# A change to a kernel

A Trainium2 kernel in raw Bass. Each change is traced through the code before it is run; then its result is given, and at the end why.

## The inputs

From the reference program:

~~~python
D_MODEL = 1024
BATCH = 1
SEQ = 512
DEPTH = 1
SSD_EXPAND = 2
D_INNER = SSD_EXPAND * D_MODEL
SSD_HEAD_DIM = 64
SSD_HEADS = D_INNER // SSD_HEAD_DIM
SSD_GROUPS = 8
SSD_STATE = 128
SSD_CONV = 5
SSD_CHUNK = 128
CONV_DIM = D_INNER + 2 * SSD_GROUPS * SSD_STATE
ATTN_HEAD_DIM = 64
ATTN_Q_HEADS = D_MODEL // ATTN_HEAD_DIM
ATTN_KV_HEADS = 4
ATTN_WIDTH = ATTN_Q_HEADS * ATTN_HEAD_DIM
KV_WIDTH = ATTN_KV_HEADS * ATTN_HEAD_DIM
WINDOW = 128
BLOCK = 128
N_BUCKETS = 32
MAX_DISTANCE = 128
D_FF = 4 * D_MODEL
EPS = 1e-6
IN_SPLITS = (D_INNER, CONV_DIM, 2 * SSD_HEADS, ATTN_WIDTH, KV_WIDTH, KV_WIDTH, 2 * D_MODEL)
N_IN = sum(IN_SPLITS)
N_MEM = 256
MIX_WIDTH = D_MODEL
M_HEADS = 4
M_WIDTH = MIX_WIDTH // 2
M_DV = M_WIDTH // M_HEADS
M_DK = M_DV // 2
CONV_K = 4
CHUNK = 64
F_BIAS_LO = 3.0
F_BIAS_HI = 6.0
A_HEADS = 4
A_DV = 128
A_WIDTH = A_HEADS * A_DV
Q_LORA = 256
KV_LORA = 128
NOPE_DIM = 128
ROPE_DIM = 64
A_QK = NOPE_DIM + ROPE_DIM
ROPE_THETA = 10000.0
X_HEADS = 4
def setup_inputs(seed=0):
    out = dict(first_inputs(seed))
    for name, value in second_inputs(seed + 1).items():
        if name != "x":
            out[name + "_2"] = value
    return out
def setup_inputs(seed=0):
    import zlib
    import numpy as np
    out = dict(_drawn_inputs(seed))
    spreads = {}
    factors = {'d_skip': 2.787,
     'attn_sink': 8.0,
     'norm_mix_g_2': 4.614,
     'conv_b_2': 7.895,
     'b_igate_2': 64.0,
     'm_out_g_2': 8.0,
     'cq_norm_g_2': 8.0,
     'ckv_norm_g_2': 6.325,
     'qk_norm_q_2': 8.0,
     'qk_norm_k_2': 8.0,
     'a_out_g_2': 7.409,
     'norm_x_g_2': 8.0,
     'norm_mem_g_2': 8.0,
     'xq_norm_g_2': 8.0,
     'xk_norm_g_2': 8.0,
     'norm_ffn_g_2': 4.51}
    for name, (base, spread) in spreads.items():
        noise = np.random.default_rng([zlib.crc32(name.encode()), seed]).standard_normal(out[name].shape)
        drawn = base * np.exp(spread * noise) if base else spread * noise
        out[name] = __import__('jax').numpy.asarray(drawn.astype(out[name].dtype))
    for name, factor in factors.items():
        out[name] = (out[name] * factor).astype(out[name].dtype)
    return out
~~~

## The kernel

This version passes the check below. Parts that the changes do not touch are left out, as marked.

~~~python
from contextlib import ExitStack
import numpy as np
import concourse.bass as bass
from concourse import mybir
F32 = mybir.dt.float32
F32R = mybir.dt.float32r
I32 = mybir.dt.int32
ALU = mybir.AluOpType
ACT = mybir.ActivationFunctionType
AX = mybir.AxisListType
P = 128
S = 512
T = S // P
D = 1024
DB = D // P
# ... lines 16 to 30 left out
M_HEADS, M_DV, M_DK = 4, 128, 64
CONV2 = 4
IF0, CQ0, CKV0, KR0, IN2 = 1536, 1544, 1800, 1928, 1992
A_HEADS, NOPE, ROPE, A_DV = 4, 128, 64, 128
A_QK = NOPE + ROPE
# ... lines 36 to 38 left out
def build_program(nc, io, out):
    ctx = ExitStack()
    with ctx:
# ... lines 42 to 53 left out
        with nc.sbuf_tensor("a_free_hi", [P, 16, S], F32) as a_free_hi, nc.sbuf_tensor("a_free_lo", [P, 16, S], F32) as a_free_lo:
# ... lines 55 to 59 left out
        banks = [ctx.enter_context(nc.psum_tensor(f"bank{i}", [P, 512], F32)) for i in range(8)]
        ident = sb("ident", [P, P])
# ... lines 62 to 76 left out
        def A(off, n):
            return arena[:, off:off + n]
# ... lines 79 to 89 left out
        def colv(name, i=0, n=1, p0=0, p1=P):
            c = col_at[name] + i
            return cols[p0:p1, c:c + n]
# ... lines 93 to 169 left out
        class Linear:
            made = []
            panels = blocks = 0
            def __init__(self, n, kb, w, offs, src):
                self.n, self.kb, self.w, self.offs, self.src = n, kb, w, offs, src
                self.parts = 1
                self.pieces = None
                self.p0, self.b0, self.nb = Linear.panels, Linear.blocks, len(offs)
                Linear.panels += n
                Linear.blocks += n * len(offs)
                Linear.made.append(self)
# ... lines 181 to 183 left out
        w_in2 = rows_of(io["w_in_2"][0])
        def column_panels(w, c0, n, width=256):
            return lambda i: w[:, :, bass.ds(i * width + c0, width)]
# ... lines 187 to 198 left out
        L_ssd = []
        for g in range(GROUPS):
            L_ssd.append((pair(B0 + g * STATE, C0 + g * STATE, STATE),
                          Linear(1, DB, 256, [0, 128], column_panels(w_in, XBC0 + g * 256, 1)),
                          Linear(1, DB, 256, [0, 128], column_panels(w_in, g * 256, 1))))
        L_gate_ssd = Linear(4, DB, 256, [0, 128], column_panels(w_in, GATE0, 4))
        L_ssd_out = tall(io["w_ssd_out"][0], 0, D)
        L_attn, L_gate_attn = [], []
        def gate_panel(b):
            return Linear(1, DB, P, [0], column_panels(w_in, GATE0 + D + b * P, 1, P))
        for g in range(KV_HEADS):
            L_attn.append((Linear(1, DB, 256, [0, 128], column_panels(w_in, Q0 + g * 256, 1)),
                           pair(K0 + g * 64, V0 + g * 64, 64)))
            Linear.blocks += 1
# ... lines 213 to 218 left out
        def mlp_linears(w1, w2):
            w1v = rows_of(w1)
            out = []
            for half in range(2):
                out.append((Linear(8, DB, 256, [0, 128], column_panels(w1v, half * 2048, 8)),
                            tall(w2, half * 16, D)))
            return out
# ... lines 226 to 239 stand in the diff
        L_gate_m.append(Linear(1, DB, 256, [0, 128], column_panels(w_in2, 1280, 1)))
        L_out2 = full(io["w_out_2"][0], D)
        L_kvx = full(io["wkv_x_2"][0], D)
        L_qx = full(io["wq_x_2"][0], 512)
        wo_x = rows_of(io["wo_x_2"][0])
        L_ox = Linear(2, 4, 512, [0, 128, 256, 384], column_panels(wo_x, 0, 2, 512))
# ... lines 246 to 248 left out
        split_ready = sem("split_ready")
        acc_ready = sem("acc_ready")
        acc_free = sem("acc_free")
# ... lines 252 to 283 left out
        def pe_panel(pe, L, i, j0, X, koff=0, ntok=S, only=None, ready=None, ks=None):
            xh, xl = X
            idx = L.p0 + i
            slot = (L.p0 + j0) % 2
            ks = ks or range(L.kb)
            if ks[0] == 0:
                pe.wait_ge(split_ready, idx + 1)
            for j, off in enumerate(L.offs):
                if only is not None and j != only:
                    continue
                blk = L.b0 + i * L.nb + j
                bank = banks[(L.b0 + j0 * L.nb + j) % 4]
                if (not isinstance(blk, int) or blk >= 4) and ks[0] == 0:
                    pe.wait_ge(acc_free, blk - 3)
                for k in ks:
                    c = k * L.w + off
                    wh, wl = w_hi[:, slot, c:c + P], w_lo[:, slot, c:c + P]
                    if ready and j == j0 == 0:
                        pe.wait_ge(*ready(k))
                    for n, (a, b) in enumerate(((wh, xh), (wh, xl), (wl, xh))):
                        mm = pe.matmul(bank[:, 0:ntok], a, b[:, koff + k, 0:ntok],
                                       start=(k == 0 and n == 0), stop=(k == L.kb - 1 and n == 2))
                if ks[-1] == L.kb - 1:
                    mm.then_inc(acc_ready, 1)
        def pe_panel_rows(pe, L, i, X, ready, koff=0):
# ... lines 309 to 311 left out
            pe.wait_ge(split_ready, L.p0 + i + 1)
# ... lines 313 to 329 left out
        def pe_panel_tokens(pe, L, i, j0, X, only=None, width=None):
            xh, xl = X
            slot = (L.p0 + j0) % 2
            width = width or L.w
            pe.wait_ge(split_ready, L.p0 + i + 1)
            for j in range(T // 2):
                if only is not None and j != only:
                    continue
                blk = L.b0 + i * L.nb + j
                pe.wait_ge(acc_free, blk - 3)
                for t in range(2):
                    tok = slice((2 * j + t) * P, (2 * j + t + 1) * P)
                    for k in range(L.kb):
                        wh, wl = (w[:, slot, k * width:(k + 1) * width] for w in (w_hi, w_lo))
                        for n, (a, b) in enumerate(((xh, wh), (xl, wh), (xh, wl))):
                            mm = pe.matmul(banks[blk % 4][:, t * width:(t + 1) * width], a[:, k, tok], b,
                                           start=(k == 0 and n == 0), stop=(k == L.kb - 1 and n == 2))
                mm.then_inc(acc_ready, 1)
        def pe_linear(pe, L, X, koff=0, ntok=S, ready=None):
# ... lines 349 to 357 left out
        def acc(L, b, p0=0, p1=P, n=S):
# ... lines 359 to 366 left out
        h_x = (h_hi, h_lo)
        a_x = (a_hi, a_lo)
        a_upper_x = (a_hi[:, 8:16, :], a_lo[:, 8:16, :])
        tp_ready, tp_hi, tp_free = sem("tp_ready"), sem("tp_hi"), sem("tp_free")
        tp_n = {"pe": 0, "act": 0, "dve": 0}
        def pe_to_features(pe, src, tiles, nb, ring=banks[4:8], ready=None, first=0):
            for b in range(first, nb):
# ... lines 374 to 377 left out
                if b >= len(ring):
                    pe.wait_ge(tp_free, n + 1 - len(ring))
# ... lines 380 to 382 left out
        def act_to_features(act, dst, d0, nb, gain, tiles, ring=banks[4:8], first=0):
            for b in range(first, nb):
                n = tp_n["act"]
                tp_n["act"] += 1
                act.wait_ge(tp_ready, n + 1)
                scale = gain(b) if gain else 1.0
                act.activation(dst[0][:, d0 + b, 0:tiles * P], ring[b % len(ring)][:, 0:tiles * P], ACT.Copy,
                               scale=scale).then_inc(tp_hi, 1)
        def dve_to_features(dve, dst, d0, nb, gain, tiles, ring=banks[4:8], first=0):
            for b in range(first, nb):
# ... lines 393 to 402 left out
                ins.then_inc(tp_free, 1)
# ... lines 404 to 417 left out
        def dve_row_stats(dve, n, width, per=1):
# ... lines 419 to 425 left out
            dve.tensor_scalar(var[:, 0:n], src, 1.0 / width, EPS, ALU.mult, ALU.add).then_inc(rs_var, 1)
# ... lines 427 to 471 left out
        def root_act(act):
            nx_n["root"] += 1
            act.wait_ge(nx_sum, nx_n["root"])
            act.activation(nstat, banks[4][:, 0:T], ACT.Sqrt, scale=1.0 / D, bias=eps_col).then_inc(nx_root, 1)
# ... lines 476 to 489 left out
        def unscaled_act(act, gain, ready, dst=h_x, slow=False):
            for b in range(DB):
                act.wait_ge(*ready(b))
                act.activation(dst[0][:, b, :], xT[:, b, :], ACT.Copy, scale=colv(gain, b)).then_inc(nx_hi, 1)
# ... lines 494 to 502 left out
        def unscaled_dve(dve, gain, b, dst=h_x):
            dve.wait_ge(nx_hi, nx_n["hd"] + 1)
            nx_n["hd"] += 1
            dve.scalar_tensor_tensor(dst[1][:, b, :], xT[:, b, :], colv(gain, b), dst[0][:, b, :].bitcast(F32), ALU.mult, ALU.subtract).then_inc(nx_lo, 1)
# ... lines 507 to 532 left out
        def post_dve(dve, post_gain, gain):
            root_dve(dve)
            for b in range(DB + 2):
                if b < DB:
                    dve.scalar_tensor_tensor(YA[:, b, :], YA[:, b, :], colv(post_gain, b), NROW[:], ALU.mult, ALU.mult).then_inc(nx_post, 1)
# ... lines 538 to 554 left out
        def start_scale_act(act):
            act.wait_ge(x_rstd, 1)
            for t in range(2, T):
                act.activation(XIN[:, t, :], XIN[:, t, :], ACT.Copy, scale=rstd[:, t:t + 1]).then_inc(x_scaled, 1)
# ... lines 559 to 585 left out
        def act_evac(act, L, dst):
            for b in range(L.n * L.nb):
                act.wait_ge(acc_ready, L.b0 + b + 1)
                act.activation(dst(b), acc(L, b), ACT.Copy).then_inc(acc_free, 1)
# ... lines 590 to 616 left out
        def dt_stage_act(act):
            act.wait_ge(acc_ready, L_dt.b0 + 1)
            act.activation(dtT[0:64, :], acc(L_dt, 0, 0, 64), ACT.Copy).then_inc(acc_free, 1)
            act.activation(tmps[7][:, 0:64], colv("a_log", 0, 64), ACT.Exp).then_inc(dt_act, 1)
            act.wait_ge(dt_dve, 1)
            act.activation(tmps[2], tmps[1], ACT.Exp).then_inc(dt_act, 1)
# ... lines 623 to 625 left out
            act.activation(OUTD, banks[5][:, 0:256], ACT.Exp).then_inc(dt_act, 1)
            act.activation(STW, banks[5][:, 256:512], ACT.Exp).then_inc(dt_act, 1)
# ... lines 628 to 703 left out
        def conv_center_act(act, g, b):
# ... lines 705 to 707 left out
            act.activation(PB[g % 2][:, b, :], acc(L, j), ACT.Identity, scale=colv(f"conv_w{CONV // 2}", cb),
                           bias=colv("conv_b", cb)).then_inc(conv_raw, 1)
# ... lines 710 to 734 left out
        TOK = ((0, 4), (2, 7), (3, 5))
        def tok_pe(pe, g, which):
            for n in which:
                b, bank = TOK[n]
# ... lines 739 to 746 left out
        def tok_act(act, g, which):
            x_ = XTOK[g % 2]
            dsts = (btok, x_[:, :, 0:128], x_[:, :, 128:256])
            for n in which:
                b, bank = TOK[n]
                act.wait_ge(gt_ready, 3 * g + n + 1)
                act.activation(dsts[n], banks[bank][:].rearrange(t_f, t=T), ACT.Copy).then_inc(gt_done, 1)
# ... lines 754 to 806 left out
        def chunk_out_pe(pe, g, c):
# ... lines 808 to 811 left out
            if c == 0:
                pe.wait_ge(tp_free, tp_n["pe"])
# ... lines 814 to 823 left out
        def chunk_act(act, g, c):
# ... lines 825 to 828 left out
            act.activation(EX, banks[4][:], ACT.Exp).then_inc(df_exp, 1)
# ... lines 830 to 866 left out
        def chunk_out_dve(dve, g, c):
# ... lines 868 to 873 left out
            dve.wait_ge(acc_free, L_ssd[g][2].b0 + 2)
# ... lines 875 to 911 left out
        def gate_act(act, L, b, dst, c0):
            act.wait_ge(acc_ready, L.b0 + b + 1)
            act.activation(dst, acc(L, b), ACT.Sigmoid, bias=colv("b_gate", c0 + b)).then_inc(acc_free, 1)
# ... lines 915 to 920 left out
        def ssd_block_pe(pe, g, b):
            if g < GROUPS:
                L, j = ssd_block(L_ssd[g], b)
                (pe_panel if b < 4 else pe_panel_tokens)(pe, L, 0, 0, h_x, only=j)
            else:
                pe_panel(pe, L_gate_ssd, b // 2, b // 2, h_x, only=b % 2)
        def ssd_stage_pe(pe):
# ... lines 928 to 938 left out
                        pe.wait_ge(st_done, 3 * g + 3)
                        gnorm_pe(pe, g - 1)
                    for b in PE_BLOCKS[c]:
                        ssd_block_pe(pe, g + 1, b)
                    chunk_out_pe(pe, g, c)
            for b in range(6, DB):
# ... lines 945 to 951 stand in the diff
            act.wait_ge(raw_landed[slot], landed_at(L.p0 + i))
            act.wait_ge(acc_ready, last_block(L.p0 + i - 2))
            act.activation(w_hi[:, slot, 0:size], raw[:, slot, 0:size], ACT.Copy).then_inc(high_by_act, 1)
        def ssd_stage_act(act):
            for b in range(4):
                conv_center_act(act, 0, b)
# ... lines 958 to 961 left out
            for g in range(GROUPS):
                conv_act(act, g, 5)
                tok_act(act, g, (0, 1))
                if g + 1 < GROUPS:
                    split_high_act(act, L_ssd[g + 1][1])
                tok_act(act, g, (2,))
                preload(act, ACT.Sqrt if g else ACT.Exp)
                if g:
                    gnorm_act(act, g - 1)
                for c in range(T):
                    chunk_act(act, g, c)
                    if g + 1 < GROUPS and c == 0:
                        split_high_act(act, L_ssd[g + 1][2])
# ... lines 975 to 1028 left out
        def ssd_out_act(act):
# ... lines 1030 to 1032 left out
            for b in range(DB):
                act.wait_ge(mt_ready, b + 1)
                act.activation(MEMT[:, b, :], banks[4 + b % 4][:, 0:N_MEM], ACT.Copy, scale=colv("norm_mem", b)).then_inc(mt_read, 1)
# ... lines 1036 to 1101 left out
        def attn_act(act, units, mem, hooks=None):
            n0 = at_base["act"]
            at_base["act"] += len(units)
            def probs(u):
# ... lines 1106 to 1110 left out
                act.activation(L, L, ACT.Exp, scale=-1.0, bias=stat[:, s:s + 1], accum_out=stat[:, s + 1:s + 2]).then_inc(at_p, 1)
            def copy(u):
# ... lines 1113 to 1117 left out
                act.activation(mem[1][n % 2][:, 0:w["n"]], turn_bank[:, 0:w["n"]], ACT.Copy).then_inc(at_c, 1)
# ... lines 1119 to 1167 left out
        def bias_act(act):
            act.wait_ge(br_ready, 1)
            act.activation(bias_row[0:16, :], banks[7][0:16, :], ACT.Copy, scale=8.0).then_inc(br_done, 1)
# ... lines 1171 to 1212 left out
        def window_pe(pe):
# ... lines 1214 to 1217 left out
            def parts(u, L, b=0):
# ... lines 1219 to 1233 left out
        def window_q_act(act, g, b):
            L = L_attn[g][0]
            act.wait_ge(acc_ready, L.b0 + b + 1)
            for i, rows in enumerate(HALVES):
                act.activation(QS[g % 2][rows, 2 * b + i, :], acc(L, b)[rows], ACT.Copy).then_inc(wq_hi, 1)
# ... lines 1239 to 1246 left out
        def window_kv_act(act, g):
# ... lines 1248 to 1251 left out
            act.activation(VT[64:128, :], acc(L, 0, 64, 128), ACT.Copy).then_inc(wk_hi, 1)
# ... lines 1253 to 1259 left out
        def window_v_act(act, g):
            L = L_attn[g][1]
            act.wait_ge(acc_ready, L.b0 + 2)
            act.activation(VTOK[g % 2], acc(L, 1)[:, 0:256].rearrange("p (t f) -> p t f", t=T), ACT.Copy).then_inc(acc_free, 1)
# ... lines 1264 to 1331 left out
        def mix_act(act):
            for b in range(DB):
                act.wait_ge(mixed, b + 1)
                act.activation(a_hi[:, 8 + b, :], YS[:, b, :], ACT.Copy).then_inc(mix_hi, 1)
# ... lines 1336 to 1339 left out
            for t in range(T):
                act.dma_start(colv("pos", t).bitcast(I32), io["positions_2"][0, t * P:(t + 1) * P].rearrange("(p o) -> p o", o=1)).then_inc(pos_loaded, 16)
            preload(act, ACT.Sqrt)
            for b in range(DB):
                act.wait_ge(acc_ready, L_o.b0 + b + 1)
                act.activation(YA[:, b, :], acc(L_o, b), ACT.Copy).then_inc(acc_free, 1)
# ... lines 1346 to 1348 left out
        def mix_dve(dve):
            def low(b):
# ... lines 1351 to 1385 left out
        def mlp_act(act, k):
            for half in range(2):
                L1, L2 = L_mlp[k][half]
                def high(b):
                    act.wait_ge(acc_free, L1.b0 + b + 1)
                    act.activation(a_hi[:, b, :], SQR[b % 2], ACT.Copy).then_inc(ml_hi, 1)
# ... lines 1392 to 1410 left out
        def mlp_dve(dve, k):
            for half in range(2):
                L1, L2 = L_mlp[k][half]
                n0 = 32 * k + 16 * half
                def low(b):
# ... lines 1416 to 1440 left out
        def split_act(act, src, d, n=S):
            sp_n["act"] += 1
            act.activation(a_hi[:, d, 0:n], src, ACT.Copy).then_inc(sp_hi, 1)
        def split_dve(dve, src, d, n=S):
            sp_n["dve"] += 1
            dve.wait_ge(sp_hi, sp_n["dve"])
            dve.tensor_tensor(a_lo[:, d, 0:n], src, a_hi[:, d, 0:n].bitcast(F32), ALU.subtract).then_inc(sp_lo, 1)
        def flat(t, b0, n):
            return t[:, b0:b0 + n, :].rearrange("p b s -> p (b s)")
        QM = A(0, 1024).rearrange("p (b s) -> p b s", b=2)
# ... lines 1451 to 1457 stand in the diff
        VM = A(4864, T * 5 * 129).rearrange("p (t h f) -> p t h f", t=T, h=5)
        OM = A(7444, 2048).rearrange("p (t f) -> p t f", t=T)
        CONV_IN = [a_free_hi[:, b, :] for b in (13, 14, 5, 6)]
        GCOL = small[:, 72:88].rearrange("p (t h) -> p t h", t=T)
        NCOL = small[:, 88:104].rearrange("p (t h) -> p t h", t=T)
        EOFF = (0, 512, 896, 1152)
        EWS = [EW, flat(a_free_hi, 8, 3)]
# ... lines 1465 to 1467 left out
        AQ, BQ = (a_free_hi[:, 11, 256 * i:256 * (i + 1)].rearrange("p (t f) -> p t f", t=T) for i in range(2))
        AK, BK = (w.rearrange("p (t f) -> p t f", t=T) for w in (A(4096, 256), a_free_hi[:, 4, 0:256]))
        CQT = A(7444, 1024).rearrange("p (t f) -> p t f", t=T)
        CKT = A(8468, 768).rearrange("p (t f) -> p t f", t=T)
        KX = a_free_hi[:, 15, 0:256].rearrange("p (t f) -> p t f", t=T)
        KR2 = a_free_hi[:, 12, :].rearrange("p (t f) -> p t f", t=T)
        TURNED = [A(o, 256).rearrange("p (h f) -> p h f", h=A_HEADS) for o in (4096, 9492)]
        QT = [flat(t, 0, 3)[:, 768 * i:768 * (i + 1)] for t in (a_free_hi, a_free_lo) for i in range(2)]
        RT = [A(3072 + 256 * t, 256) for t in range(T)]
        KT = [RING[0], RING[1], a_free_lo[:, 3, :], a_free_hi[:, 15, :]]
        SQUARES = [a_free_hi[:, 3, :], a_free_hi[:, 12, :]]
        K_SQUARES = [a_free_hi[:, b, 256 * i:256 * (i + 1)].rearrange("p (h f) -> p h f", h=2) for b in (3, 12) for i in range(2)]
        VL = flat(a_free_lo, 11, 4).rearrange("p (h t f) -> p h t f", h=A_HEADS, t=T)
        QN, KN = a_free_hi[:, 4:8, :], a_free_lo[:, 4:8, :]
        QR, KR = a_free_hi[:, 13:15, :], a_free_lo[:, 15, :]
# ... lines 1483 to 1486 left out
        ml = {k: sem("ms_" + k) for k in ("gates", "rows", "conv", "uc", "qk", "act", "dve", "pe", "arg", "exp", "w", "num", "out", "bc", "head", "ss", "root")}
        lt = {k: sem("lt_" + k) for k in ("ang", "sin", "table", "ss", "root", "inverse", "low", "kr", "red", "qn", "k", "kn", "turn", "kept")}
# ... lines 1489 to 1513 left out
        def rope_tables_act(act):
            act.wait_ge(lt["ang"], 1)
            k, c = A(2176, 128), A(2304, 128)
            for dst, src, sign in ((SINM, k, -1.0), (SINP, k, 1.0), (COS, c, 1.0)):
                act.activation(dst.rearrange("p t f -> p (t f)"), src, ACT.Sin, scale=sign).then_inc(lt["sin"], 1)
# ... lines 1519 to 1559 left out
        def conv_act2(act, b):
            act.wait_ge(ml["conv"], b + 1)
            act.activation(RING[b % 2], RING[b % 2], ACT.Silu).then_inc(ml["uc"], 1)
            act.wait_ge(ml["uc"], b + 1)
            split_act(act, RING[b % 2], b)
        def gates_in_act(act):
            act.wait_ge(acc_ready, L_if.b0 + 1)
            act.activation(GATE_ROWS, acc(L_if, 0, 0, 2 * M_HEADS), ACT.Copy).then_inc(acc_free, 1)
        def gates_dve(dve):
            r2, e, u, lnu, d1, m, lf = GATE_PARTS
            f = GATES[:, :, M_HEADS:2 * M_HEADS]
            dve.wait_ge(ml["gates"], 1)
            for t in range(T):
                ins = dve.scalar_tensor_tensor(GATES[:, t, :], banks[4][:, 8 * t:8 * t + 8], nstat[:, t:t + 1], colv("if_bias", 0, 8), ALU.mult, ALU.add)
            dve_link(ins)
            dve.scalar_tensor_tensor(r2, f, -1.0, f, ALU.mult, ALU.min).then_inc(ml["dve"], 1)
            dve.wait_ge(ml["act"], 1)
            dve.tensor_scalar(u, e, 1.0, None, ALU.add).then_inc(ml["dve"], 1)
            dve.wait_ge(ml["dve"], 2)
            dve.wait_ge(ml["act"], 2)
            softplus_tail(dve, e, u, lnu, d1, m, e)
            dve.scalar_tensor_tensor(lf, f, 0.0, e, ALU.min, ALU.subtract).then_inc(ml["dve"], 1)
        def gate_rows_dve(dve):
            r2, r3, r4, r5 = ROW
            dve.wait_ge(ml["rows"], 1)
            zero = cmask[0:4, 0:1].broadcast_to([4, S])
            dve_link(dve.tensor_tensor_scan(r4, banks[5][0:4, :], zero, 0.0, ALU.add, ALU.add))
            dve_link(dve.tensor_tensor(r2, banks[6][0:4, :], r4, ALU.subtract))
            dve_link(dve.tensor_tensor_scan(r3, r2, r2, 0.0, ALU.max, ALU.max))
            dve_link(dve.tensor_tensor(r5, r4, r3, ALU.add))
            dve_link(dve.tensor_scalar(r3, r3, -1.0, None, ALU.mult))
            dve.drain().then_inc(ml["dve"], 1)
        def gates_act(act):
            r2, e, u, lnu = GATE_PARTS[0:4]
            act.wait_ge(ml["dve"], 1)
            act.activation(e, r2, ACT.Exp).then_inc(ml["act"], 1)
            act.wait_ge(ml["dve"], 2)
            act.activation(lnu, u, ACT.Ln).then_inc(ml["act"], 1)
        def tokens_act(act, L, i, dst, func=ACT.Copy, width=None, only=None):
            width = width or L.w
            for j in range(T // 2):
                if only is not None and j != only:
                    continue
                act.wait_ge(acc_ready, L.b0 + i * L.nb + j + 1)
                for t in range(2):
                    row = 2 * j + t
                    out_ = dst(row)
                    src = acc(L, i * L.nb + j)[:, t * width:(t + 1) * width]
                    if len(out_.shape) == 3:
                        src = src.rearrange("p (h f) -> p h f", h=out_.shape[1])
                    ins = act.activation(out_, src, func, scale=nstat[:, row:row + 1])
                ins.then_inc(acc_free, 1)
        def cq_act(act, j):
# ... lines 1613 to 1625 stand in the diff
                ins = act.activation(lstat[:, c:c + T], lstat[:, c:c + T], ACT.Sqrt, scale=1.0 / n, bias=eps_col)
            ins.then_inc(lt["root"], 1)
        def low_rank_scale_act(act):
            act.wait_ge(lt["inverse"], 1)
            for t in range(T):
                act.activation(CQT[:, t, :], CQT[:, t, :], ACT.Copy, scale=lstat[:, t:t + 1])
            for t in range(T):
                ins = act.activation(CKT[:, t, 0:128], CKT[:, t, 0:128], ACT.Copy, scale=lstat[:, 4 + t:5 + t])
            ins.then_inc(lt["low"], 1)
        def low_rank_dve(dve):
# ... lines 1636 to 1638 left out
            dve_link(dve.tensor_tensor(KX, CKT[:, :, 128:192], lstat[:, 8:12].unsqueeze(2).broadcast_to([P, T, ROPE]), ALU.mult))
            dve.wait_ge(lt["table"], 8)
            rotate_dve(dve, KX, TURNED[1], AK, BK, [KR2[:, :, 0:64], KR2[:, :, 64:128]]).then_inc(lt["kr"], 1)
        def q_block_act(act, i):
            t, j = i // 2, i % 2
            bank = acc(L_uq, i, 0, P, 384)
            act.wait_ge(acc_ready, L_uq.b0 + i + 1)
            act.activation(QT[t][:, j * 384:(j + 1) * 384], bank, ACT.Copy)
            if i >= 2:
                act.wait_ge(lt["red"], i - 1)
            act.activation(SQUARES[i % 2][:, 0:384], bank, ACT.Square).then_inc(acc_free, 1)
        def q_root_act(act, t):
            act.wait_ge(lt["red"], 2 * t + 2)
            c = 12 + 8 * t
            act.activation(lstat[:, c:c + 4], lstat[:, c:c + 4], ACT.Sqrt, scale=1.0 / NOPE, bias=eps_col)
            act.activation(lstat[:, c + 4:c + 8], lstat[:, c + 4:c + 8], ACT.Sqrt, scale=1.0 / ROPE, bias=eps_col).then_inc(lt["root"], 1)
        def q_sums_dve(dve, i):
            t, j = i // 2, i % 2
            c = 12 + 8 * t + 2 * j
            dve.wait_ge(acc_free, L_uq.b0 + i + 1)
            sq = SQUARES[i % 2][:, 0:384].rearrange("p (h f) -> p h f", h=2)
            dve.tensor_reduce(lstat[:, c:c + 2], sq[:, :, 0:NOPE], AX.X, ALU.add)
            dve.tensor_reduce(lstat[:, c + 4:c + 6], sq[:, :, NOPE:A_QK], AX.X, ALU.add).then_inc(lt["red"], 1)
        def q_norm_dve(dve, t):
            c = 12 + 8 * t
            q = QT[t].rearrange("p (h f) -> p h f", h=A_HEADS)
            dve.wait_ge(lt["root"], t + 2)
            dve_link(dve.reciprocal(lstat[:, c:c + 8], lstat[:, c:c + 8]))
            dve.tensor_tensor(q[:, :, 0:NOPE], q[:, :, 0:NOPE], lstat[:, c:c + 4].unsqueeze(2).broadcast_to([P, A_HEADS, NOPE]), ALU.mult)
            dve_link(dve.tensor_tensor(TURNED[0], q[:, :, NOPE:A_QK], lstat[:, c + 4:c + 8].unsqueeze(2).broadcast_to([P, A_HEADS, ROPE]), ALU.mult))
            if t == 0:
                dve.wait_ge(ml["pe"], 1)
            tables = (w[:, t:t + 1, :].broadcast_to([P, A_HEADS, ROPE]) for w in (AQ, BQ))
            rotate_dve(dve, TURNED[0], TURNED[1], *tables, [RT[t].rearrange("p (h f) -> p h f", h=A_HEADS)]).then_inc(lt["qn"], 1)
        def k_block_act(act, i):
            t, j = i // 2, i % 2
            kv = acc(L_ukv, i).rearrange("p (h f) -> p h f", h=2)
            act.wait_ge(acc_ready, L_ukv.b0 + i + 1)
            act.activation(KT[t][:, j * 256:(j + 1) * 256].rearrange("p (h f) -> p h f", h=2), kv[:, :, 0:NOPE], ACT.Copy)
            act.activation(VL[:, 2 * j:2 * j + 2, t, :], kv[:, :, NOPE:256], ACT.Copy)
            act.wait_ge(lt["red"], 2 * T + max(i - 3, 0))
            act.activation(K_SQUARES[i % 4], kv[:, :, 0:NOPE], ACT.Square).then_inc(acc_free, 1)
        def k_sums_dve(dve, i):
            t, j = i // 2, i % 2
            c = 44 + 4 * t + 2 * j
            dve.wait_ge(acc_free, L_ukv.b0 + i + 1)
            dve.tensor_reduce(lstat[:, c:c + 2], K_SQUARES[i % 4], AX.X, ALU.add).then_inc(lt["red"], 1)
        def k_root_act(act):
            act.wait_ge(lt["red"], 4 * T)
            act.activation(lstat[:, 44:60], lstat[:, 44:60], ACT.Sqrt, scale=1.0 / NOPE, bias=eps_col).then_inc(lt["root"], 1)
# ... lines 1689 to 1697 left out
        def turn_pe(pe, f):
            if f >= 4:
                pe.wait_ge(lt["kept"], 6 if 6 <= f < 9 else f - 2 if f == 9 else f - 3)
            bank = turned_bank(f)
            if f < 4:
                pe.wait_ge(lt["qn"], f + 1)
                parts = [(h * P, QT[f][:, h * A_QK:h * A_QK + NOPE]) for h in range(A_HEADS)]
            elif f < 6:
                first = 2 * (f - 4)
                pe.wait_ge(lt["qn"], first + 2)
                parts = [(c * 256 + n * P, RT[first + n][:, c * P:(c + 1) * P]) for c in range(2) for n in range(2)]
            else:
                pe.wait_ge(lt["kn"], f - 5)
                parts = [(h * P, KT[f - 6][:, h * P:(h + 1) * P]) for h in range(A_HEADS)]
            for c, part in parts:
                mm = pe.transpose(bank[:, c:c + P], part, ident[:])
            mm.then_inc(lt["turn"], 1)
        def turned_act(act, f):
            act.wait_ge(lt["turn"], f + 1)
            bank = turned_bank(f)
            if 4 <= f < 6:
                first = 256 * (f - 4)
                act.activation(QR[:, :, first:first + 256], bank[:].rearrange("p (c s) -> p c s", c=2), ACT.Copy).then_inc(lt["kept"], 1)
            else:
                dst, gain, t = (QN, "qn", f) if f < 4 else (KN, "kn", f - 6)
                act.activation(dst[:, :, t * P:(t + 1) * P], bank[:].rearrange("p (h f) -> p h f", h=A_HEADS), ACT.Copy,
                               scale=colv(gain)).then_inc(lt["kept"], 1)
        def up_pe(pe, L, i, k0, width):
            t, j = i // 2, i % 2
            blk = L.b0 + i
            tok = slice(t * P, (t + 1) * P)
            pe.wait_ge(acc_free, blk - 3)
            for k in range(L.kb):
                c = k * L.w + j * width
                wh, wl = (w[:, L.p0 % 2, c:c + width] for w in (w_hi, w_lo))
                for n, (a, b) in enumerate(((a_hi, wh), (a_lo, wh), (a_hi, wl))):
                    mm = pe.matmul(banks[blk % 4][:, 0:width], a[:, k0 + k, tok], b, start=(k == 0 and n == 0), stop=(k == L.kb - 1 and n == 2))
            mm.then_inc(acc_ready, 1)
        def mlstm_pe(pe):
# ... lines 1737 to 1749 stand in the diff
                pe.wait_ge(acc_free, blk - 3)
                slot, c = L_low.p0 % 2, QK0 + h * P
# ... lines 1752 to 1766 stand in the diff
            pe_to_features(pe, CKT, T, 1, banks[6:7])
            pe.wait_ge(lt["kr"], 1)
# ... lines 1769 to 1788 stand in the diff
            pe_panel_tokens(pe, L_gate_m[1], 0, 0, h_x, only=0)
            mlstm_bc_pe(pe, 0)
            pe_panel_tokens(pe, L_gate_m[1], 0, 0, h_x, only=1)
            for f in range(6, 10):
                turn_pe(pe, f)
            pe.wait_ge(acc_free, L_gate_m[1].b0 + 2)
            for h in range(M_HEADS):
# ... lines 1796 to 1803 left out
                if h + 1 < M_HEADS:
                    mlstm_bc_pe(pe, h + 1)
                else:
                    pe.wait_ge(ml["exp"], 4 * M_HEADS)
                if h == 0:
                    pe.wait_ge(lt["kept"], 10)
                for bj in range(T):
# ... lines 1811 to 1814 left out
                    for bs in range(bj + 1):
                        c = EOFF[bs] + (bj - bs) * P
                        mm = pe.matmul(banks[2 + bj][:, 0:129], EWS[h % 2][:, c:c + P], VM[:, bs, h + 1, :], start=(bs == 0), stop=(bs == bj))
                    mm.then_inc(ml["num"], 1)
        def mlstm_bc_pe(pe, h):
# ... lines 1820 to 1823 left out
            pe.matmul(banks[7][:], ident[0:4, h:h + 1].broadcast_to([4, P]), ROW[1], start=True, stop=True).then_inc(ml["bc"], 1)
# ... lines 1825 to 1829 left out
        def mlstm_exp_act(act, h):
            act.wait_ge(ml["arg"], h + 1)
            if h >= 2:
                act.wait_ge(ml["num"], 4 * (h - 1))
            for bs in range(T):
                c, n, g = EOFF[bs], S - bs * P, GCOL[:, bs, h:h + 1]
                ins = act.activation(EWS[h % 2][:, c:c + P], MDIAG[h % 2][:, bs * P:(bs + 1) * P], ACT.Exp, bias=g)
                if n > P:
# ... lines 1838 to 1888 stand in the diff
            tokens_act(act, L_gate_m[1], 0, lambda t: OM[:, t, 256:512], ACT.Sigmoid, only=0)
            preload(act, ACT.Exp)
            mlstm_exp_act(act, 0)
            tokens_act(act, L_gate_m[1], 0, lambda t: OM[:, t, 256:512], ACT.Sigmoid, only=1)
            preload(act, ACT.Exp)
            for f in range(6, 10):
                turned_act(act, f)
            for h in range(M_HEADS):
                if h + 1 < M_HEADS:
# ... lines 1898 to 1900 left out
                for bj in range(T):
                    u = 4 * h + bj
                    act.wait_ge(ml["out"], u + 1)
                    act.activation(a_free_hi[:, h, bj * P:(bj + 1) * P], VM[:, bj, h, 0:128], ACT.Square, accum_out=ss[:, u:u + 1])
            act.drain().then_inc(ml["ss"], 1)
            act.wait_ge(ml["ss"], 1)
            act.activation(rstd[:, 0:16], ss[:, 0:16], ACT.Sqrt, scale=1.0 / M_DV, bias=eps_col).then_inc(ml["root"], 1)
        def mlstm_dve(dve):
# ... lines 1909 to 1924 stand in the diff
            dve_link(dve.tensor_scalar(MMASK, m_gt[:].bitcast(F32), NEG, None, ALU.mult))
            mlstm_arg_dve(dve, 0)
            for h in range(M_HEADS):
                for bs in range(T):
                    u = 4 * h + bs
                    n = S - bs * P
# ... lines 1931 to 1934 left out
                if h + 1 < M_HEADS:
# ... lines 1936 to 1942 left out
                dve_link(dve.tensor_tensor(size, size, NCOL[:, :, h], ALU.max))
                dve_link(dve.reciprocal(inverse, size))
                for bj in range(T):
                    dve.tensor_scalar(VM[:, bj, h, 0:128], banks[2 + bj][:, 0:128], inverse[:, bj:bj + 1], None, ALU.mult).then_inc(ml["out"], 1)
# ... lines 1947 to 1955 left out
        def latent_units():
            units = []
            for h in range(A_HEADS):
                rows = slice(64 * (h % 2), 64 * (h % 2) + 64)
# ... lines 1960 to 1968 left out
        def latent_pe(pe):
            first = tp_n["pe"]
            hooks = {HEAD_AT["turn"] + h: [lambda h=h: pe_to_features(pe, OM, T, h + 1, OM_RING, counted(ml["head"], 0), first=h)] for h in range(4)}
            pe.wait_ge(ml["out"], 4 * M_HEADS)
            attn_pe(pe, latent_units(), AMEM, hooks)
            pe.wait_ge(tp_free, first + 4)
# ... lines 1975 to 2014 left out
        def memory_pool(pool):
            memory = MEMB.rearrange("p (b s) -> p b s", b=DB)
            pool.wait_ge(mem_loaded, 16)
            pool.wait_ge(acc_ready, L_gate_m[1].b0 + 2)
# ... lines 2019 to 2021 left out
        def sums_pe(pe, col, squares, p0=0, tiles=T):
# ... lines 2023 to 2036 left out
        def scale_dve(dve, n, outs, p0=0, tiles=T):
# ... lines 2038 to 2090 left out
        def kvx_act(act, b):
            act.wait_ge(acc_ready, L_kvx.b0 + b + 1)
            dst = XK[:, b, :] if b < X_HEADS else XVT[:, b - X_HEADS, :]
            act.activation(dst, acc(L_kvx, b, 0, P, N_MEM), ACT.Copy).then_inc(acc_free, 1)
        def cross_act(act):
# ... lines 2096 to 2106 left out
            for b in range(4):
                act.wait_ge(xa_v, b + 1)
                act.activation(XV[:, :, b * P:(b + 1) * P], banks[5 + b % 2][:, 0:N_MEM].rearrange("p (t f) -> p t f", t=X_TILES),
                               ACT.Copy).then_inc(xa_vt, 1)
            act.wait_ge(la["sum"], 2 * X_HEADS)
            act.activation(lstat[:, 0:cross_cols], SUM_BANK[:, 0:cross_cols], ACT.Sqrt, scale=1.0 / X_HD, bias=eps_col).then_inc(la["root"], 1)
# ... lines 2113 to 2139 left out
        def _(sp):
            cols_sync(sp, first_cols, first_cols_loaded)
            for L in Linear.made:
# ... lines 2143 to 2145 left out
                def load(i, j0):
                    idx = L.p0 + i
                    slot = (L.p0 + j0) % 2
                    if not isinstance(idx, int) or idx >= 2:
                        sp.wait_ge(split_ready, idx - 1)
                    dst = raw[:, slot, 0:L.kb * L.w].rearrange("p (k n) -> p k n", k=L.kb)
                    if L.pieces:
                        for at, k, width, c, n, src in L.pieces:
                            part = raw[:, slot, at:at + k * width].rearrange("p (k n) -> p k n", k=k)[:, :, c:c + n]
                            sp.dma_start(part, src).then_inc(raw_landed[slot], 16)
# ... lines 2156 to 2169 left out
        def _(pool):
# ... lines 2171 to 2195 left out
            def split(idx, slot, size, landed, free):
# ... lines 2197 to 2203 left out
                if by_act:
                    pool.wait_ge(high_by_act, HIGH_BY_ACT.index(idx) + 1)
                high = idx - sum(p < (idx if isinstance(idx, int) else L.p0) for p in HIGH_BY_ACT)
                for k in range(0 if by_act else PIECES):
                    part = slice(k * n, (k + 1) * n)
                    pool.tensor_tensor(w_hi[:, slot, part], raw[:, slot, part], one[:].broadcast_to([P, n]), ALU.mult).then_inc(split_hi, 1)
                for k in range(PIECES):
                    part = slice(k * n, (k + 1) * n)
# ... lines 2212 to 2214 left out
                ins.then_inc(split_ready, 1)
# ... lines 2216 to 2326 left out
def kernel(**inputs):
# ... lines 2328 to 2331 left out
    for name, a in {**inputs, **constants()}.items():
        a = np.ascontiguousarray(a)
        arrays[f"in_{name}"] = a
        io[name] = nc.dram_tensor(f"in_{name}", a.shape, mybir.dt.from_np(a.dtype), kind="ExternalInput").ap()
# ... lines 2336 to 2339 left out
~~~

## The check

Each version is built for the chip and then run in the instruction-level simulator with its race detector on. The run must end, and the outputs must be finite and agree with the reference within bounds. A version can fail by a data race, a semaphore race, a deadlock, NaN or inf, wrong values, a read of memory that it has not written, or a refusal by the build. The simulator fills memory that was never written with NaN and refuses most reads of bytes that still belong to an earlier tile.

## Change 1, to the kernel above

~~~diff
--- before.py
+++ after.py
@@ -226,14 +226,15 @@
         L_mlp = [mlp_linears(io["w_mlp_in"][0], io["w_mlp_out"][0])]
         L_u = Linear(2, DB, 256, [0, 128], column_panels(w_in2, 0, 2))
         L_cq = Linear(1, DB, 256, [0, 128], lambda i: w_in2[:, :, CQ0:CQ0 + 256])
-        L_if = Linear(1, DB, P, [0], lambda i: w_in2[:, :, IF0:IF0 + P])
+        L_va = Linear(1, DB, 256, [0, 128], column_panels(w_in2, 512, 1))
         L_low = Linear(1, DB, 256, [0] * (T // 2 + M_HEADS), None)
         LOW_W, QK0 = 192, DB * 192
         L_low.parts = 3
         L_low.pieces = [(0, DB, LOW_W, 0, LOW_W, w_in2[:, :, CKV0:IN2])]
         for n, w in enumerate(("wq_m_2", "wk_m_2")):
             L_low.pieces.append((QK0, M_HEADS, P, n * 64, 64, io[w][0].rearrange("h p e -> p h e")))
-        L_v = Linear(2, DB, 256, [0, 128], column_panels(w_in2, 512, 2))
+        L_vb = Linear(1, DB, 256, [0, 128], column_panels(w_in2, 768, 1))
+        L_if = Linear(1, DB, P, [0], lambda i: w_in2[:, :, IF0:IF0 + P])
         L_uq = Linear(1, 2, 768, [0] * 2 * T, lambda i: rows_of(io["w_uq_2"][0]))
         L_gate_m = [Linear(1, DB, 256, [0, 128], column_panels(w_in2, 1024, 1))]
         L_ukv = Linear(1, 1, 1024, [0] * 2 * T, lambda i: rows_of(io["w_ukv_2"][0]))
@@ -945,7 +946,7 @@
                 ssd_block_pe(pe, GROUPS, b)
             pe.wait_ge(y_done, 4 * GROUPS)
             gnorm_pe(pe, GROUPS - 1)
-        HIGH_BY_ACT = list(range(L_ssd[1][1].p0, L_gate_ssd.p0)) + [L_low.p0, L_v.p0, L_v.p0 + 1] + [L.p0 for L in L_gate_m]
+        HIGH_BY_ACT = list(range(L_ssd[1][1].p0, L_gate_ssd.p0)) + [L.p0 for L in (L_va, L_low, L_vb, *L_gate_m)]
         high_by_act = sem("high_by_act")
         def split_high_act(act, L, i=0):
             slot, size = (L.p0 + i) % 2, L.kb * L.w
@@ -1451,7 +1452,7 @@
         KM = A(1024, 1024).rearrange("p (b s) -> p b s", b=2)
         RING = [A(2048, 512), A(2560, 512)]
         EW = A(3072, 1280)
-        ROW = [r[0:4, :] for r in (EW[:, 0:512], A(4352, 512), EW[:, 512:1024], RING[0])]
+        ROW = [r[0:4, :] for r in (a_free_hi[:, 13, :], A(4352, 512), a_free_hi[:, 14, :], RING[0])]
         GATE_ROWS = a_free_hi[0:2 * M_HEADS, 15, :]
         GATES = A(9236, 32).rearrange("p (t g) -> p t g", t=T)
         GATE_PARTS = [A(9268 + 16 * i, 16).rearrange("p (t h) -> p t h", t=T) for i in range(7)]
@@ -1613,13 +1614,13 @@
             tokens_act(act, L_cq, 0, lambda t: CQT[:, t, :], only=j)
         def ckv_act(act, j):
             tokens_act(act, L_low, 0, lambda t: CKT[:, t, :], width=LOW_W, only=j)
-        def low_rank_squares_act(act):
-            act.wait_ge(acc_free, L_low.b0 + 2)
+        def low_rank_squares_act(act, parts):
             unused = flat(a_free_hi, 4, 4)
-            for c, n, src in ((0, 256, CQT), (4, 128, CKT[:, :, 0:128]), (8, 64, CKT[:, :, 128:192])):
+            for c, n, src in parts:
                 for t in range(T):
                     w = 128 * (c + t)
                     act.activation(unused[:, w:w + n] if c else a_free_lo[:, 4 + t, 0:n], src[:, t, :], ACT.Square, accum_out=lstat[:, c + t:c + t + 1])
+        def low_rank_root_act(act):
             act.drain().then_inc(lt["ss"], 1)
             act.wait_ge(lt["ss"], 1)
             for c, n in ((0, 256), (4, 128), (8, 64)):
@@ -1737,13 +1738,8 @@
             pe_panel_rows(pe, L_u, 0, h_x, normed("mix2"))
             pe_panel_with_root(pe, L_u, 1)
             pe_panel_tokens(pe, L_cq, 0, 0, h_x)
-            pe_panel(pe, L_if, 0, 0, h_x)
-            pe_panel_tokens(pe, L_low, 0, 0, h_x, only=0, width=LOW_W)
-            pe.wait_ge(acc_free, L_if.b0 + 1)
-            for t in range(T):
-                mm = pe.transpose(banks[4][:, 8 * t:8 * t + 8], GATE_ROWS[:, t * P:(t + 1) * P], ident[0:8, 0:8])
-            mm.then_inc(ml["gates"], 1)
-            pe_panel_tokens(pe, L_low, 0, 0, h_x, only=1, width=LOW_W)
+            pe_panel_tokens(pe, L_va, 0, 0, h_x)
+            pe_panel_tokens(pe, L_low, 0, 0, h_x, width=LOW_W)
             pe.wait_ge(sp_lo, 4)
             for h in range(M_HEADS):
                 blk = L_low.b0 + T // 2 + h
@@ -1752,15 +1748,8 @@
                 for n, (a, b) in enumerate(((w_hi, a_hi), (w_hi, a_lo), (w_lo, a_hi))):
                     mm = pe.matmul(banks[blk % 4][:], a[:, slot, c:c + P], b[:, h, :], start=(n == 0), stop=(n == 2))
                 mm.then_inc(acc_ready, 1)
-            pe_panel_tokens(pe, L_v, 0, 0, h_x, only=0)
-            pe.wait_ge(ml["dve"], 3)
-            for bank, part in ((banks[5], GATE_PARTS[6]), (banks[6], GATES[:, :, 0:M_HEADS])):
-                for t in range(T):
-                    mm = pe.transpose(bank[0:M_HEADS, t * P:(t + 1) * P], part[:, t, :], ident[:])
-            mm.then_inc(ml["rows"], 1)
-            pe_panel_tokens(pe, L_v, 0, 0, h_x, only=1)
-            pe_panel_tokens(pe, L_v, 1, 1, h_x, only=0)
-            pe.wait_ge(ml["dve"], 4)
+            pe_panel_tokens(pe, L_vb, 0, 0, h_x)
+            pe_panel(pe, L_if, 0, 0, h_x)
             pe.wait_ge(lt["low"], 1)
             low = tp_n["pe"]
             pe_to_features(pe, CQT, T, 2, banks[4:6])
@@ -1769,20 +1758,29 @@
             for t in range(T):
                 mm = pe.transpose(banks[7][:, t * P:(t + 1) * P], KR2[:, t, :], ident[:])
             mm.then_inc(lt["kr"], 1)
-            pe_panel_tokens(pe, L_v, 1, 1, h_x, only=1)
+            pe.wait_ge(acc_free, L_if.b0 + 1)
+            pe.wait_ge(tp_free, low + 1)
+            for t in range(T):
+                mm = pe.transpose(banks[4][:, 8 * t:8 * t + 8], GATE_ROWS[:, t * P:(t + 1) * P], ident[0:8, 0:8])
+            mm.then_inc(ml["gates"], 1)
+            pe.wait_ge(split_ready, L_uq.p0 + 1)
             pe.wait_ge(tp_free, low + 3)
+            for i in range(2 * T):
+                up_pe(pe, L_uq, i, 8, 384)
+            pe.wait_ge(ml["dve"], 3)
+            for bank, part in ((banks[5], GATE_PARTS[6]), (banks[6], GATES[:, :, 0:M_HEADS])):
+                for t in range(T):
+                    mm = pe.transpose(bank[0:M_HEADS, t * P:(t + 1) * P], part[:, t, :], ident[:])
+            mm.then_inc(ml["rows"], 1)
+            pe_panel_tokens(pe, L_gate_m[0], 0, 0, h_x)
+            pe.wait_ge(split_ready, L_ukv.p0 + 1)
+            for i in range(2 * T):
+                up_pe(pe, L_ukv, i, 10, 512)
             pe.wait_ge(ml["act"], 3)
             for r, c in ((0, 0), (2, 16)):
                 for t in range(T):
                     mm = pe.transpose(banks[6][:, c + t * 4:c + t * 4 + 4], ROW[r][:, t * P:(t + 1) * P], ident[0:4, 0:4])
             mm.then_inc(ml["pe"], 1)
-            pe.wait_ge(split_ready, L_uq.p0 + 1)
-            for i in range(2 * T):
-                up_pe(pe, L_uq, i, 8, 384)
-            pe_panel_tokens(pe, L_gate_m[0], 0, 0, h_x)
-            pe.wait_ge(split_ready, L_ukv.p0 + 1)
-            for i in range(2 * T):
-                up_pe(pe, L_ukv, i, 10, 512)
             pe.wait_ge(ml["act"], 4)
             for f in range(6):
                 turn_pe(pe, f)
@@ -1838,51 +1836,54 @@
                     ins = act.activation(EWS[h % 2][:, c + P:c + n], banks[7][:, (bs + 1) * P:S], ACT.Exp, bias=g)
                 ins.then_inc(ml["exp"], 1)
         def mlstm_act(act):
+            split_high_act(act, L_va)
             conv_act2(act, 0)
             cq_act(act, 0)
             conv_act2(act, 1)
             cq_act(act, 1)
             split_high_act(act, L_low)
             conv_act2(act, 2)
-            gates_in_act(act)
-            split_high_act(act, L_v, 0)
+            conv_act2(act, 3)
+            for j in range(2):
+                tokens_act(act, L_va, 0, lambda t: VM[:, t, 1:3, 0:128], only=j)
+                if j == 0:
+                    act.wait_ge(acc_free, L_cq.b0 + 2)
+                    low_rank_squares_act(act, [(0, 256, CQT)])
+            split_high_act(act, L_vb)
             ckv_act(act, 0)
-            conv_act2(act, 3)
-            gates_act(act)
             ckv_act(act, 1)
-            low_rank_squares_act(act)
             for h in range(M_HEADS):
                 act.wait_ge(acc_ready, L_low.b0 + T // 2 + h + 1)
                 p0 = 64 * (h % 2)
                 act.activation(QM[p0:p0 + 64, h // 2, :], acc(L_low, T // 2 + h, 0, 64), ACT.Copy)
                 act.activation(KM[p0:p0 + 64, h // 2, :], acc(L_low, T // 2 + h, 64, P), ACT.Copy).then_inc(acc_free, 1)
-            split_high_act(act, L_v, 1)
+            low_rank_squares_act(act, [(4, 128, CKT[:, :, 0:128]), (8, 64, CKT[:, :, 128:192])])
+            low_rank_root_act(act)
+            tokens_act(act, L_vb, 0, lambda t: VM[:, t, 3:5, 0:128], only=0)
             low_rank_scale_act(act)
-            for i in range(2):
-                for j in range(2):
-                    if i and j:
-                        act_to_features(act, a_x, 8, 2, lambda b: colv("cq", b), T, banks[4:6])
-                        act_to_features(act, a_x, 10, 1, lambda b: colv("ckv"), T, banks[6:7])
-                        act.wait_ge(lt["kr"], 2)
-                        act.activation(KR, banks[7][:], ACT.Copy)
-                    tokens_act(act, L_v, i, lambda t: VM[:, t, 2 * i + 1:2 * i + 3, 0:128], only=j)
-                if i == 0:
-                    act.wait_ge(ml["dve"], 4)
-                    act.activation(ROW[2], ROW[3], ACT.Exp, scale=-1.0).then_inc(ml["act"], 1)
+            tokens_act(act, L_vb, 0, lambda t: VM[:, t, 3:5, 0:128], only=1)
+            gates_in_act(act)
+            act_to_features(act, a_x, 8, 2, lambda b: colv("cq", b), T, banks[4:6])
+            act_to_features(act, a_x, 10, 1, lambda b: colv("ckv"), T, banks[6:7])
+            act.wait_ge(lt["kr"], 2)
+            act.activation(KR, banks[7][:], ACT.Copy)
             split_high_act(act, L_gate_m[0])
             for i in range(2 * T):
                 q_block_act(act, i)
-                if i == 0:
-                    act.wait_ge(ml["pe"], 1)
-                    act.activation(GCOL, banks[6][:, 0:16].rearrange("p (t h) -> p t h", t=T), ACT.Copy)
-                    act.activation(NCOL, banks[6][:, 16:32].rearrange("p (t h) -> p t h", t=T), ACT.Copy).then_inc(ml["act"], 1)
+                if i == 1:
+                    gates_act(act)
                 if i >= 3 and i % 2:
                     q_root_act(act, (i - 3) // 2)
             q_root_act(act, T - 1)
             tokens_act(act, L_gate_m[0], 0, lambda t: OM[:, t, 0:256], ACT.Sigmoid)
             split_high_act(act, L_gate_m[1])
+            act.wait_ge(ml["dve"], 4)
+            act.activation(ROW[2], ROW[3], ACT.Exp, scale=-1.0).then_inc(ml["act"], 1)
             for i in range(2 * T):
                 k_block_act(act, i)
+            act.wait_ge(ml["pe"], 1)
+            act.activation(GCOL, banks[6][:, 0:16].rearrange("p (t h) -> p t h", t=T), ACT.Copy)
+            act.activation(NCOL, banks[6][:, 16:32].rearrange("p (t h) -> p t h", t=T), ACT.Copy).then_inc(ml["act"], 1)
             for f in range(6):
                 turned_act(act, f)
             k_root_act(act)
@@ -1909,16 +1910,16 @@
             ones_v = VM[:, :, :, 128:129]
             dve.memset(ones_v, 1.0)
             conv_dve2(dve)
-            gates_dve(dve)
-            gate_rows_dve(dve)
             low_rank_dve(dve)
             dve_to_features(dve, a_x, 8, 2, lambda b: colv("cq", b), T, banks[4:6])
             dve_to_features(dve, a_x, 10, 1, lambda b: colv("ckv"), T, banks[6:7])
+            gates_dve(dve)
             for i in range(2 * T):
                 q_sums_dve(dve, i)
                 if i >= 3 and i % 2:
                     q_norm_dve(dve, (i - 3) // 2)
             q_norm_dve(dve, T - 1)
+            gate_rows_dve(dve)
             for i in range(2 * T):
                 k_sums_dve(dve, i)
             k_norm_dve(dve)
~~~

### Trace

1. Hunks in order.
   - Linears: L_v (2 panels) becomes L_va and L_vb; L_if moves behind L_vb.
   - HIGH_BY_ACT names L_va, L_low, L_vb and the two gates.
   - ROW[0] and ROW[2] move from EW to a_free_hi blocks 13 and 14.
   - low_rank_squares_act takes `parts` and loses its acc_free wait; low_rank_root_act is split off (lt "ss", "root").
   - mlstm_pe, three hunks: L_if comes later; gate transposes (bank 4) follow the low-rank turns; row transposes (banks 5, 6) follow L_uq; the ml["pe"] transposes (bank 6) follow L_ukv.
   - mlstm_act: a new order of splits, token copies and gate steps; the ROW[2] Exp and the GCOL/NCOL copies sit around the k blocks.
   - mlstm_dve: gates_dve follows dve_to_features; gate_rows_dve follows all q_norm_dve calls.

2. Panel numbers. With L_u.p0 = p: L_cq p+2, L_va p+3, L_low p+4, L_vb p+5, L_if p+6, L_uq p+7. L_uq held p+7 before too (1+1+2 panels between). In HIGH_BY_ACT the order is va, low, vb, gate0, gate1, and mlstm_act calls split_high_act in that order. Can the first call block? It waits for `last_block(L.p0 + i - 2)`, the last block of L_u panel 1, and no printed ACT step of mlstm_act stands in front of that block on PE. L_low waits for L_cq block 1 and L_vb for L_va block 1, both already awaited on ACT. These close.

3. Block numbers relative to L_u.b0: cq 4-5, va 6-7, low 8-13, vb 14-15, if 16, uq 17-24, gate0 25-26, ukv 27-34. PE issues them in that order. ACT frees va, low 0-1, low 2-5, vb, if in the same order. The dropped `act.wait_ge(acc_free, L_low.b0 + 2)` covered CQT and CKT writes. CQT is now covered by the L_cq wait. For CKT, the last ckv_act write comes before four QM/KM pairs on ACT, with no printed semaphore wait on acc_free for it. The four waits on acc_ready for L_low blocks 2-5 lie between; block 13 needs acc_free >= 10 relative, which counts blocks 0-9, so PE's release of it follows completion of both ckv blocks. Closed by `pe.wait_ge(acc_free, blk - 3)`.

4. Shared bytes on a_free_hi block 15. `GATE_ROWS = a_free_hi[0:2 * M_HEADS, 15, :]` and `KX = a_free_hi[:, 15, 0:256]` overlap in partitions 0-7, columns 0-255. Before the change, gates were read and done on DVE ahead of low_rank_dve. Now DVE writes KX and reads it in `rotate_dve(dve, KX, ...).then_inc(lt["kr"], 1)`, while ACT runs gates_in_act after low_rank_scale_act and the vb copies. Is the ACT write ordered after the KX read? gates_in_act waits only for `acc_ready` of L_if. PE issues L_if before `pe.wait_ge(lt["low"], 1)` and before `pe.wait_ge(lt["kr"], 1)`; L_if's printed waits are split_ready and acc_free. ACT's own `act.wait_ge(lt["kr"], 2)` comes after the write. Nothing printed orders the pair. In time, the vb and L_if matmuls probably leave DVE long finished, but no semaphore says so. This is a data race on the printed lines.

5. ROW in blocks 13 and 14. These are CONV_IN[0] and [1]; gate_rows_dve runs after conv_dve2 on DVE. QR covers 13:15, written by turned_act 4 and 5; ACT has then passed `act.wait_ge(ml["pe"], 1)`, so the transposes have read ROW[0] and ROW[2]. ROW[3] is RING[0], which is also KT[0]: the Exp reads it ahead of k_block_act(0) on ACT, whose queue the Trainium skill's TensorE page calls strict FIFO. No clash is seen.

6. Bank 4: the gate transposes wait `tp_free, low + 1`, the release of bank 4's feature block. ACT's part of that block is ordered through tp_hi, whose DVE wait is in a left-out line. This is not followed further.

7. The gate chain against the q chain. ml["dve"] values: r2 gives 1, u gives 2, lf gives 3, and the drain in gate_rows_dve gives 4. ml["act"] values: e gives 1, lnu gives 2, ROW[2] Exp gives 3, NCOL gives 4. The only printed increment of ml["pe"] is after the ROW transposes on PE, behind `pe.wait_ge(ml["act"], 3)`.

8. DVE by hand. gates_dve needs ml["gates"] 1 (PE before L_uq) and ml["act"] 1 and 2 (ACT after q_block_act 1), and both arrive. Then q_sums_dve runs for i = 0, 1, 2, 3, giving lt["red"] = 4. At i = 3, q_norm_dve(dve, 0) waits lt["root"] >= 2, which q_root_act(act, 0) supplies. It then meets the unchanged lines `if t == 0:` / `dve.wait_ge(ml["pe"], 1)`. That wait protected RT[0] at A(3072) from the old ROW in EW; ROW has left those bytes, but the wait stands.

9. Can ml["pe"] reach 1 there? PE needs ml["act"] >= 3. ACT gives 3 only after `act.wait_ge(ml["dve"], 4)`. The fourth ml["dve"] comes from gate_rows_dve, which DVE issues after q_norm_dve(dve, T - 1). DVE is standing in q_norm_dve(dve, 0). The cycle is DVE -> PE -> ACT -> DVE.

10. Where the others stop. ACT: q_block_act 4 and 5 want red 3 and 4, which exist, and q_root_act(1) wants 4. q_block_act 6 wants red 5, which never comes. PE: uq blocks 17-24 and gate0 blocks 25, 26 want acc_free 22 and 23 relative, met by uq i = 4 and 5. Block 27 of L_ukv wants 24, which needs uq i = 6 freed, so PE stops there at the latest, ahead of `pe.wait_ge(ml["act"], 3)`. All three engines are stopped with unmet waits, independent of timing. Could a left-out line feed ml["pe"] early? mlstm_pe is printed from L_u to this point, and the old code used the value 1 precisely for these transposes.

11. Remaining places. gate_rows_dve needs ml["rows"], given after ml["dve"] 3 on PE, so it would be satisfiable if reached. The GCOL/NCOL copies after the k blocks would also be fine once ml["pe"] exists.

12. Weighing. Two faults stand. The KX/GATE_ROWS pair of step 4 is unordered and earlier in program time, but whether it is reported depends on the detector seeing an access pair far apart in time. The cycle of step 9 is certain on every schedule: q_norm_dve(0) waits for a PE signal that needs the later gate_rows_dve. The certain fault ranks first, so the forecast is a deadlock, with the data race as the alternative.

Verdict before the run: it deadlocks (chance of passing: 2 in 100).

### Result

The version failed with a data race.

~~~text
RaceCondition: Single-core race (core 0)
WRITE(a_free_hi) without proper synchronization with prior op READ(a_free_hi) which is DVE instruction #1180, but this WRITE is only synchronized with DVE instructions through #1174.
Prior Instruction I-7386 : DVE TensorTensor out=[dt.float32@a_free_hi_set+6208:[[8192, 128], [128, 4], [1, 64]]] in=[dt.float32@a_free_hi_set+7680:[[8192, 128], [1, 256]], dt.float32@arena_set+9492:[[10240, 128], [1, 256]]] op=AluOpType.add  update:S[lt_kr]++1
Current Instruction I-4305 : ACT Activation wait:S[acc_ready]>=170 out=[dt.float32@a_free_hi_set+7680:[[8192, 8], [1, 512]]] in=[dt.float32@bank1_set:[[512, 8], [1, 512]], 0, 1, 0] func=ActivationFunctionType.Copy  update:S[acc_free]++1
~~~

## Trying a fix

Step 4 found this fault: DVE #1180 reads `KX` at offset 7680 = 15 * 512 and raises `lt_kr`; ACT writes `GATE_ROWS` there after only `acc_ready` >= 170. ACT needs that first increment beforehand. The same moved gate chain makes step 9's cycle, so the obsolete `ml["pe"]` wait must go too.

~~~diff
--- before.py
+++ after.py
@@ -1668,6 +1668,4 @@
             dve.tensor_tensor(q[:, :, 0:NOPE], q[:, :, 0:NOPE], lstat[:, c:c + 4].unsqueeze(2).broadcast_to([P, A_HEADS, NOPE]), ALU.mult)
             dve_link(dve.tensor_tensor(TURNED[0], q[:, :, NOPE:A_QK], lstat[:, c + 4:c + 8].unsqueeze(2).broadcast_to([P, A_HEADS, ROPE]), ALU.mult))
-            if t == 0:
-                dve.wait_ge(ml["pe"], 1)
             tables = (w[:, t:t + 1, :].broadcast_to([P, A_HEADS, ROPE]) for w in (AQ, BQ))
             rotate_dve(dve, TURNED[0], TURNED[1], *tables, [RT[t].rearrange("p (h f) -> p h f", h=A_HEADS)]).then_inc(lt["qn"], 1)
@@ -1863,4 +1861,5 @@
             low_rank_scale_act(act)
             tokens_act(act, L_vb, 0, lambda t: VM[:, t, 3:5, 0:128], only=1)
+            act.wait_ge(lt["kr"], 1)
             gates_in_act(act)
             act_to_features(act, a_x, 8, 2, lambda b: colv("cq", b), T, banks[4:6])
~~~

DVE raises `lt["kr"]` after `low_rank_root_act`, before it needs ACT again, so the new wait can be met. PE's second increment follows the counted one. `RT` spans 3072 to 4096, which `ROW` has left, so the removed wait guards nothing printed there; DVE then reaches `gate_rows_dve`. The risk is an overlap in left-out lines exposed by earlier scratch or value writes, which leaves a pass likely but not certain. Chance of passing: 77 in 100.

The patched version failed with a data race.

~~~text
RaceCondition: Single-core race (core 0)
WRITE(arena) without proper synchronization with prior op READ(arena) which is Activation instruction #782, but this WRITE is only synchronized with Activation instructions through #776.
Prior Instruction I-4374 : ACT Activation wait:S[ms_dve]>=4 out=[dt.float32@a_free_hi_set+7168:[[8192, 4], [1, 512]]] in=[dt.float32@arena_set+2048:[[10240, 4], [1, 512]], 0, -1, 0] func=ActivationFunctionType.Exp  update:S[ms_act]++1
Current Instruction I-4376 : ACT Activation wait:S[acc_ready]>=181 out=[dt.float32@arena_set+2048:[[10240, 128], [1, 256]]] in=[dt.float32@bank0_set:[[512, 128], [256, 2], [1, 128]], 0, 1, 0] func=ActivationFunctionType.Copy 
~~~

### A second try, on top of the first

The first fault is gone, and so is the cycle: ACT passes `ml["dve"]` >= 4. The new message is another race that they hid. ACT #782 is the Exp into `ROW[2]` (7168 = 14 * 512) that reads `ROW[3]`, which is `RING[0]`, arena 2048. `k_block_act(act, 0)` then writes `KT[0]`, the same `RING[0]`, columns 0 to 255. It waits for `acc_ready` >= 181, but PE issues that block before `pe.wait_ge(ml["act"], 3)`, so ACT is only known through #776. Moving the Exp directly before the k blocks set this off; step 5's reliance on the queue order does not satisfy the check. The repair must wait for the Exp's completion, which is the third `ml["act"]` increment, before the first k block.

~~~diff
--- before.py
+++ after.py
@@ -1879,4 +1879,5 @@
             act.wait_ge(ml["dve"], 4)
             act.activation(ROW[2], ROW[3], ACT.Exp, scale=-1.0).then_inc(ml["act"], 1)
+            act.wait_ge(ml["act"], 3)
             for i in range(2 * T):
                 k_block_act(act, i)
~~~

The Exp raises `ml["act"]` to 3 and needs nothing behind the new wait, so no cycle forms and the read is complete before `KT[0]` is written. The fourth increment comes from ACT after the wait, so it cannot race. GCOL and NCOL precede `k_root_act`, whose `lt["root"]` increment DVE likely awaits in `k_norm_dve`. The remaining risk is a third overlap in the later k, turn or mLSTM steps, whose lines are partly left out. Chance of passing: 80 in 100.

The patched version passed the check.

The run confirms that the three edits pass the check together; the patched version was not run on a chip. The patch cures both races by waiting for the completion of the last `KX` read and of the Exp. It gives up the overlap of the `gates_in_act` copy with the `KX` rotation. No run tested the removed `ml["pe"]` wait alone, so the cycle is recounted, not proven. The forecasts guessed at left-out lines. No other printed place to mend is seen.

## Why change 1 failed

The deciding rule comes from the messages: between two compute instructions, a write must be synchronized with the earlier read of its bytes. Before the change, `gates_dve` waited for `ml["gates"]` before `low_rank_dve` wrote `KX`, so the two names of block 15 were used in turn.

The second race follows the same rule within one engine: the check wants the read's completion known through a wait or an explicit drain, and the order of the queue alone is not enough for it. Before the change, the Exp that read `ROW[3]` stood ahead of all q blocks, and ACT waited for `ml["pe"]`, which PE gives only after `ml["act"]` >= 3.

The architecture page of the Trainium skill calls unsynced concurrent access to the same memory a real hazard, so a chip is exposed to the first race. Whether its timing would let ACT overtake DVE is not run. For the second race both accesses sit in ACT's one in-order queue. No run shows that a chip would meet it, so the wait on `ml["act"]` >= 3 is shown only to satisfy the check.

The trace in hindsight. Step 4 found the exact pair. Step 12 went wrong in ranking it second: "whether it is reported depends on the detector seeing an access pair far apart in time". That was assumed. The message judges by ordering ("only synchronized with DVE instructions through #1174"), not by closeness.

The printed code also fixes which fault is met first. `gates_dve` waits for `ml["gates"]`. PE gives that only after `pe.wait_ge(acc_free, L_if.b0 + 1)`, the increment of the racing write. DVE reaches `q_norm_dve(dve, 0)` only after that, so the write precedes the stall on every schedule.

The cycle of steps 8 to 10 recounts correctly, but no run kept that wait and got as far. With it removed, the next run reached the k blocks.

Step 5 missed the second race. It saw that `RING[0]` is also `KT[0]` and took ACT's queue order as enough; the check did not.

Step 6 left the order on bank 4 open; neither message concerns it.

To carry over. When a reordering leaves both an unordered pair and a later wait cycle, trace whether the racing access must complete before any engine reaches the cycle; if so, forecast the race. For each moved read or write of a shared block, list the block's other names and find the semaphore wait, the explicit drain, or the chain of waits through other engines, that orders the earlier access before the later one. Here that is the last read before the next write, and this check asks for it also when one engine does both.
